# A change to a kernel

A Trainium2 kernel in Tile for eight cores. Each change is traced through the code before it is run; then its result is given, and at the end why.

## The inputs

From the reference program:

~~~python
D_MODEL = 1024
BATCH = 1
SEQ = 512
DEPTH = 2
GRID_W = 64
HEAD_DIM = 64
N_HEADS_TOTAL = D_MODEL // HEAD_DIM
A_HEADS = N_HEADS_TOTAL // 4
B_Q_HEADS = N_HEADS_TOTAL // 2
B_KV_HEADS = B_Q_HEADS // 4
C_HEADS = N_HEADS_TOTAL // 4
A_WIDTH = A_HEADS * HEAD_DIM
B_Q_WIDTH = B_Q_HEADS * HEAD_DIM
B_KV_WIDTH = B_KV_HEADS * HEAD_DIM
C_WIDTH = C_HEADS * HEAD_DIM
N_BRANCH = 3
IN_SPLIT_SIZES = (A_WIDTH, A_WIDTH, A_WIDTH, B_Q_WIDTH, B_KV_WIDTH, B_KV_WIDTH,
                  C_WIDTH, C_WIDTH, C_WIDTH, N_BRANCH * D_MODEL)
IN_WIDTH = 3 * A_WIDTH + B_Q_WIDTH + 2 * B_KV_WIDTH + 3 * C_WIDTH + N_BRANCH * D_MODEL
A_PATTERNS = ((128, 1), (512, 4), (2048, 16))
C_WIN_ROWS = 8
C_WIN_COLS = 16
Q_BLOCK = 128
ROPE_THETA = 10000.0
D_FF = 3 * D_MODEL
CONV_WIDTH = 3
EPS = 1e-6
NEG_INF = -1e30
kernel_name = 'hybrid_gated_dilated_axial_neighborhood_encoder'
_drawn_inputs = setup_float32
def setup_float32(seed: int = 0) -> dict:
    key = jax.random.key(0)
    ks = jax.random.split(key, 16)
    f32 = jnp.float32
    def nrm(k, shape, scale):
        return jax.random.normal(k, shape, f32) * scale
    kb = jax.random.split(ks[5], 3)
    w_branch = jnp.concatenate([
        nrm(kb[0], (DEPTH, A_WIDTH, D_MODEL), A_WIDTH ** -0.5),
        nrm(kb[1], (DEPTH, B_Q_WIDTH, D_MODEL), B_Q_WIDTH ** -0.5),
        nrm(kb[2], (DEPTH, C_WIDTH, D_MODEL), C_WIDTH ** -0.5)], axis=1)
    return {
        'x': nrm(ks[0], (BATCH, SEQ, D_MODEL), 1.0),
        'w_in': nrm(ks[1], (DEPTH, D_MODEL, IN_WIDTH), D_MODEL ** -0.5),
        'b_gate': nrm(ks[2], (DEPTH, N_BRANCH * D_MODEL), 0.1),
        'qk_gain': 1.0 + nrm(ks[3], (DEPTH, N_BRANCH, 2, HEAD_DIM), 0.05),
        'rel_pos_bias': nrm(ks[4], (DEPTH, C_HEADS, 2 * C_WIN_ROWS - 1, 2 * C_WIN_COLS - 1), 0.5),
        'w_branch': w_branch,
        'w_out': nrm(ks[6], (DEPTH, D_MODEL, D_MODEL), D_MODEL ** -0.5),
        'norm_mix': 1.0 + nrm(ks[7], (DEPTH, D_MODEL), 0.05),
        'norm_ffn': 1.0 + nrm(ks[8], (DEPTH, D_MODEL), 0.05),
        'w_up': nrm(ks[9], (DEPTH, D_MODEL, 2 * D_FF), D_MODEL ** -0.5),
        'conv_w': nrm(ks[10], (DEPTH, CONV_WIDTH, 2 * D_FF), CONV_WIDTH ** -0.5),
        'conv_b': nrm(ks[11], (DEPTH, 2 * D_FF), 0.02),
        'w_down': nrm(ks[12], (DEPTH, D_FF, D_MODEL), D_FF ** -0.5),
    }
def setup_float32(seed=0):
    import zlib
    import numpy as np
    out = dict(_drawn_inputs(seed))
    spreads = {}
    factors = {'b_gate': 7.395, 'qk_gain': 4.835, 'norm_mix': 3.452}
    for name, (base, spread) in spreads.items():
        noise = np.random.default_rng([zlib.crc32(name.encode()), seed]).standard_normal(out[name].shape)
        drawn = base * np.exp(spread * noise) if base else spread * noise
        out[name] = __import__('jax').numpy.asarray(drawn.astype(out[name].dtype))
    for name, factor in factors.items():
        out[name] = (out[name] * factor).astype(out[name].dtype)
    return out
def setup_inputs():
    return {k: jnp.asarray(v).astype(jnp.bfloat16) for k, v in setup_float32(0).items()}
~~~

## The kernel

This version passes the check below. Parts that the changes do not touch are left out, as marked.

~~~python
import math
import ml_dtypes
import numpy as np
import concourse.bass as bass
from concourse import mybir
F16 = mybir.dt.float16
BF = mybir.dt.bfloat16
F32 = mybir.dt.float32
ACTF = mybir.ActivationFunctionType
ALU = mybir.AluOpType
AX = mybir.AxisListType
GROUPS = [list(range(8))]
EPS = 1e-6
S = 512
NB = 896
# ... lines 16 to 26 left out
def _constants():
# ... lines 28 to 30 left out
    x = np.arange(NB)[None, :]
    rel = x - p - 384
    cnt = np.zeros((128, NB), np.int64)
# ... lines 34 to 36 left out
    ta = np.full((128, NB), -1e30)
# ... lines 38 to 40 left out
    tb = np.zeros((128, NB))
    c = np.arange(128)[:, None] % 64
    c2 = np.arange(NB)[None, :] % 64
# ... lines 44 to 46 left out
    bias = np.concatenate([np.stack([ta, tb, tcc]), np.stack([eye * s_a, eye, eye])], axis=2).astype(bf)
# ... lines 48 to 52 left out
    a2 = np.concatenate([ang(np.floor(t / 64), 32), ang(t % 64, 32)], axis=1)
    a3 = np.zeros((512, 32), np.float32)
    cs = []
    for a in (a1, a2, a3):
        a = a.astype(np.float64)
        co, si = np.cos(a), np.sin(a)
        full = np.stack([np.concatenate([co, co], 1), np.concatenate([-si, si], 1)], axis=1)
        cs.append(full.reshape(4, 128, 2, 64).transpose(1, 0, 2, 3).reshape(128, 512))
# ... lines 61 to 63 left out
    cs = np.concatenate([cs, is_c], axis=2)
    w2 = np.zeros((128, 192), np.float32)
    for u in range(2):
        for dc in range(31):
            w2[u * 31 + dc, 79 + 64 * u - dc] = 1.0
    return bias, cs, w2.astype(bf), eye.astype(bf), eye.astype(np.float16)
def kernel(tc, ins, outs):
    nc = tc.nc
    bias_np, cs_np, w2_np, eyeb_np, eyeh_np = _constants()
    bias_d = nc.inline_tensor(bias_np, name="c_bias")
    cs_d = nc.inline_tensor(cs_np, name="c_cs")
    w2_d = nc.inline_tensor(w2_np, name="c_w2")
    eyeb_d = nc.inline_tensor(eyeb_np, name="c_eyeb")
    eyeh_d = nc.inline_tensor(eyeh_np, name="c_eyeh")
    def offsets(eng):
        p = eng.partition_id()
        def step(base, deltas):
            v = None
            for at, d in deltas:
                term = (p >= at) * d
                v = term if v is None else v + term
            return eng.snap(v + base)
        o = {}
        o["p"] = p
        o["q"] = eng.snap(p * 128 + (p >= 2) * 512 + (p >= 6) * 256)
        o["k0"] = step(256, ((1, 128), (2, 896), (4, 64), (6, 448), (7, 128)))
        o["k1"] = step(320, ((1, 128), (2, 832), (4, 64), (6, 512), (7, 128)))
        o["v0"] = step(512, ((1, 128), (2, 768), (4, 64), (6, 576), (7, 128)))
        o["v1"] = step(576, ((1, 128), (2, 704), (4, 64), (6, 640), (7, 128)))
        return o
    x_in, out = ins["x"], outs[0]
    w_in = ins["w_in"]
    from contextlib import ExitStack
    with ExitStack() as es:
        wp = es.enter_context(tc.tile_pool(name="wp", bufs=1))
        ap = es.enter_context(tc.tile_pool(name="ap", bufs=1))
        wk = es.enter_context(tc.tile_pool(name="wk", bufs=2))
        psm = es.enter_context(tc.tile_pool(name="psm", bufs=1, space=bass.MemoryType.PSUM))
        def bank(i, shape, dt=F32):
            return psm.tile(shape, dt, name=f"b{i}", tag=f"b{i}")
        sy = nc.sync
# ... lines 105 to 111 stand in the diff
        xt = ap.tile([128, 4, 1024], BF, name="xt", tag="xt")
        for t in range(4):
            sy.dma_start(out=xt[:, t, :], in_=x_in[0, t * 128:(t + 1) * 128, :])
        eyeb = wp.tile([128, 128], BF, name="eyeb")
        eyeh = wp.tile([128, 128], F16, name="eyeh")
        eyef = wp.tile([128, 128], F32, name="eyef")
        nc.scalar.dma_start(out=eyeb[:], in_=eyeb_d[:, :])
        nc.scalar.dma_start(out=eyeh[:], in_=eyeh_d[:, :])
        wqkv, wg, wbr, wo, wu, wd = {}, {}, {}, {}, {}, {}
        own = so["p"] * 128
        def load_in(l):
            a = wp.tile([128, 8, 384], BF, name=f"wqkv{l}")
            src = w_in[l].rearrange("(k p) c -> p k c", p=128)
            for key, c0, n in (("q", 0, 128), ("k0", 128, 64), ("k1", 192, 64), ("v0", 256, 64), ("v1", 320, 64)):
                sy.dma_start(out=a[:, :, c0:c0 + n], in_=src[:, :, bass.ds(so[key], n)])
            wqkv[l] = a
        def load_gate(l):
            src = w_in[l].rearrange("(k p) c -> p k c", p=128)
            a = wp.tile([128, 8, 3, 128], BF, name=f"wg{l}")
            for br in range(3):
                for q in range(2):
                    sy.dma_start(out=a[:, 4 * q:4 * q + 4, br, :], in_=src[:, 4 * q:4 * q + 4, bass.ds(own + (2304 + 1024 * br), 128)])
            wg[l] = a
        def load_sq(dst, key, nm, l, k):
            a = wp.tile([128, k, 128], BF, name=f"{nm}{l}")
            src = ins[key][l].rearrange("(k p) c -> p k c", p=128)
            for q in range(2):
                sy.dma_start(out=a[:, 4 * q:4 * q + 4], in_=src[:, 4 * q:4 * q + 4, bass.ds(own, 128)])
            dst[l] = a
        def load_up(l):
            a = wp.tile([128, 8, 2, 384], BF, name=f"wu{l}")
            srcu = ins["w_up"][l].rearrange("(k p) c -> p k c", p=128)
            for g in range(2):
                for q in range(2):
                    sy.dma_start(out=a[:, 4 * q:4 * q + 4, g, :], in_=srcu[:, 4 * q:4 * q + 4, bass.ds(so["p"] * 384 + 3072 * g, 384)])
            wu[l] = a
        def load_down(l):
            a = wp.tile([128, 8, 3, 128], BF, name=f"wd{l}")
            srcd = ins["w_down"][l].rearrange("(r p i) c -> p r i c", r=8, p=128)
            for q in range(2):
# ... lines 152 to 157 stand in the diff
        load_sq(wbr, "w_branch", "wbr", 0, 8)
        load_sq(wo, "w_out", "wo", 0, 8)
        load_up(0)
        load_down(0)
        load_in(1)
        load_gate(1)
        def hold_loads(x):
            t = wk.tile([1, 2], x.dtype, name="hold", tag="hold", bufs=1)
# ... lines 166 to 174 stand in the diff
        rp = []
        def load_rp(l):
            r = wp.tile([14, 2, 2, 31], BF, name=f"rp{l}")
            srcr = ins["rel_pos_bias"][l, bass.ds(ghs, 2)]
            for u in range(2):
# ... lines 180 to 188 stand in the diff
        gp.dma_start(out=rows[10:12, :], in_=ins["norm_ffn"][:, bass.ds(gown, 128)])
        gp.dma_start(out=rows[12:18, :], in_=ins["b_gate"].rearrange("l (r c) -> (l r) c", r=3)[:, bass.ds(gown, 128)])
        gp.dma_start(out=crow[0:12, :], in_=ins["conv_w"].rearrange("l j (g c) -> (l j g) c", g=2)[:, bass.ds(gpid * 384, 384)])
# ... lines 192 to 198 stand in the diff
        nc.vector.memset(mhalf[:], -0.5)
        vecs = wp.tile([128, 10], F32, name="vecs")
        cvec = wp.tile([128, 3, 16], F32, name="cvec")
        g1v = wp.tile([128, 8], F32, name="g1v")
        def warm_pe(n, bk):
            ps = bank(bk, [128, 512])
            for _ in range(n):
                nc.tensor.matmul(ps[:], lhsT=eyeb[:], rhs=xt[:, 0, 0:512] if len(rbca) == 0 else kz[0][:], start=True, stop=True)
        def load_vecs():
            ps = bank(4, [128, 66], BF)
            nc.tensor.transpose(ps[:, 0:18], rows[:], eyeb[0:18, 0:18])
            for i in range(3):
                nc.tensor.transpose(ps[:, 18 + 16 * i:34 + 16 * i], crow[:, i::3], eyeb[0:16, 0:16])
            nc.vector.tensor_copy(vecs[:], ps[:, 8:18])
            nc.vector.tensor_copy(cvec[:], ps[:, 18:66].rearrange("p (i c) -> p i c", i=3))
            nc.vector.tensor_scalar(out=vecs[:, 4:10], in0=vecs[:, 4:10], scalar1=0.5, scalar2=None, op0=ALU.mult)
        def col(a, i):
            return a[:, i:i + 1]
        def conv_w(l, j, g, i):
            return cvec[:, i, l * 6 + j * 2 + g:l * 6 + j * 2 + g + 1]
        def conv_b(l, g, i):
            return cvec[:, i, 12 + l * 2 + g:13 + l * 2 + g]
        cosg, sing = [], []
        csv = cst[:, 0:512].rearrange("p (t a d) -> p t a d", t=4, a=2)
        def rope_tables(l):
            cg = wp.tile([128, 4, 2, 64], F32, name=f"cosg{l}", tag="cosg")
            sg = wp.tile([128, 4, 2, 64], F32, name=f"sing{l}", tag="sing")
            for qk in range(2):
                sc = 0.125 if qk == 0 else 1.0
                for dst, w, d0, s0, n in ((cg, 0, 0, 0, 64), (sg, 1, 0, 32, 32), (sg, 1, 32, 0, 32)):
                    nc.vector.scalar_tensor_tensor(
                        out=dst[:, :, qk, d0:d0 + n], in0=csv[:, :, w, d0:d0 + n], scalar=sc,
                        in1=gainb[:, l, None, qk * 64 + s0:qk * 64 + s0 + n].broadcast_to([128, 4, n]), op0=ALU.mult, op1=ALU.mult)
            cosg.append(cg)
            sing.append(sg)
        Tb = {}
        rTs = {}
        def bias_rows(l, bk):
            rT = rTs[l] = wk.tile([128, 28], BF, name="rT", tag="rT")
            nc.vector.memset(rT[:], 0.0)
# ... lines 239 to 267 stand in the diff
                dg = wk.tile([128, 128], F16, name="dg", tag="dg", bufs=4)
                nc.vector.tensor_scalar(out=dg[:], in0=eyeh[:], scalar1=rstd[:, t:t + 1], scalar2=None, op0=ALU.mult)
                dgs.append(dg)
            return dgs
        def rstd_rows(dgs, bc, bk):
            ps = bank(bk, [128, len(dgs) * 128])
            for t, dg in enumerate(dgs):
                nc.tensor.matmul(ps[:, t * 128:(t + 1) * 128], lhsT=ones_h[:], rhs=dg[:], start=True, stop=True)
            nc.scalar.copy(bc, ps[:])
        def gather(dst, src, stream=None):
            with tc.collective(replica_groups=GROUPS, shared_outs=[dst], sems=1, stream=stream) as cc:
                (r,) = cc.sems
                inc = cc.remote_dma_broadcast_einops(dst, src, remote_sem=r, repeat="R p f -> S p R f")
                cc.wait_inc(r, inc, acquire=[dst])
        def sumsq_part(xh, nm, bk):
            sq = wk.tile([128, 256], BF, name="sqb", tag="sqb")
            nc.scalar.activation(sq[:], xh, ACTF.Square)
            ps = bank(bk, [128, 2])
            for t in range(2):
                nc.tensor.matmul(ps[:, t:t + 1], lhsT=sq[:, t * 128:(t + 1) * 128], rhs=ones_b[:], start=True, stop=True)
            part = ap.tile([128, 2], F32, name=f"part{nm}")
            nc.vector.tensor_copy(part[:], ps[:])
            allp = ap.tile([128, 8, 2], F32, name=f"allp{nm}")
            gather(allp[:], part[:], stream=f"s{nm[-1]}")
            return allp
        def sumsq_total(allp, nm):
            ss = ap.tile([128, 2], F32, name=f"ss{nm}")
            nc.vector.tensor_reduce(out=ss[:], in_=allp[:].rearrange("p r t -> p t r"), axis=AX.X, op=ALU.add)
            return ss
        H = (slice(0, 256), slice(256, 512))
        rbca = {}
        kz = [ap.tile([128, 512], F16, name=f"kz{h}") for h in range(2)]
        nc.vector.memset(kz[0][:], 0.0)
        nc.vector.memset(kz[1][:], 0.0)
        vaug = ap.tile([128, 4, 2, 65], F16, name="vaug")
        nc.vector.memset(vaug[:], 1.0)
# ... lines 304 to 314 stand in the diff
        for k in range(8):
            ps = bank(k % 4, [128, 512], BF)
            for t in range(4):
                nc.tensor.transpose(ps[:, t * 128:(t + 1) * 128], xt[:, t, k * 128:(k + 1) * 128], eyeb[:])
            if k % 2 == 0:
                nc.vector.tensor_scalar(out=hT[:, k, :], in0=ps[:], scalar1=g1v[:, k:k + 1], scalar2=None, op0=ALU.mult)
# ... lines 321 to 332 stand in the diff
            qT = wk.tile([128, 512], F16, name="qT", tag="qT")
            U = {}
            def qkv_mm(t):
                ps = U["mm", t] = bank(t, [128, 512])
# ... lines 337 to 344 stand in the diff
                pv = ps[:, 0:256].rearrange("p (a h d) -> p a h d", a=2, h=2)
                t1 = U["t1", t] = wk.tile([128, 2, 2, 64], F32, name="t1", tag="t1", bufs=3)
# ... lines 347 to 361 stand in the diff
            def qkv_qk(t):
                nc.scalar.activation(vaug[:, t, :, 0:64], U["mm", t][:, 256:384].rearrange("p (h d) -> p h d", h=2), ACTF.Copy, scale=stats[t][0])
                qk = U["qk", t] = wk.tile([128, 4, 64], F16, name="qk", tag="qk")
                nc.vector.tensor_tensor(out=qk[:], in0=U["t1", t][:].rearrange("p a h d -> p (a h) d"), in1=U["rs", t][:, :, None].broadcast_to([128, 4, 64]), op=ALU.mult)
            def qkv_out(t):
                qk = U["qk", t]
                pk = bank(4, [128, 128], F16)
                pq = bank(5, [128, 128], F16)
                qf = qk[:].rearrange("p g d -> p (g d)")
                nc.tensor.transpose(pk[:], qf[:, 128:256], eyeh[:])
                nc.tensor.transpose(pq[:], qf[:, 0:128], eyeh[:])
                ts = slice(t * 128, (t + 1) * 128)
                nc.scalar.copy(kz[0][0:64, ts], pk[0:64, :])
                nc.scalar.copy(kz[1][64:128, ts], pk[64:128, :])
                nc.scalar.copy(qT[:, ts], pq[:])
            gorder = (0, 2, 1)
            gps = {}
            def gate_mm(j, lo, hi, bk):
                if lo == 0:
                    gps[j] = bank(bk, [128, 512])
# ... lines 382 to 391 stand in the diff
            for t in range(4):
# ... lines 393 to 398 stand in the diff
            qkv_qk(0)
            qkv_rope(2)
            qkv_sq(3)
            qkv_out(0)
            gate_mm(0, 0, 6, 7)
            qkv_qk(1)
            qkv_rope(3)
            qkv_out(1)
            gate_mm(0, 6, 8, 7)
# ... lines 408 to 414 stand in the diff
            if l == 1:
                hold_loads(rstds[1][0:1, 0:2])
                load_up(1)
            Tf = Tb[l]
            oall = ap.tile([128, 8, 512], F16, name="oall", tag="oall")
            def att_s(u):
                t, h = u // 2, u % 2
                ps = bank(1 + u % 2, [128, 512])
                nc.tensor.matmul(ps[:], lhsT=sid, rhs=Tf[h][:, 384 - 128 * t:896 - 128 * t], start=True, stop=False)
                nc.tensor.matmul(ps[:], lhsT=qT[:, t * 128:(t + 1) * 128], rhs=kz[h][:], start=False, stop=True)
                nm = wk.tile([128, 1], F32, name="nm", tag="nm", bufs=4)
                nc.vector.tensor_reduce(out=nm[:], in_=ps[:], axis=AX.X, op=ALU.max, negate=True)
                U["s", u] = (ps, nm)
            def att_exp(u):
                ps, nm = U["s", u]
                pr = U["p", u] = wk.tile([128, 512], F16, name="pr", tag="pr", bufs=3)
                nc.scalar.activation(pr[:], ps[:], ACTF.Exp, bias=nm[:])
            def att_t(u):
                pr = U["p", u]
                pt = bank(3 + u % 2, [128, 512], F16)
                for c in range(4):
                    nc.tensor.transpose(pt[:, c * 128:(c + 1) * 128], pr[:, c * 128:(c + 1) * 128], eyeh[:])
                pT = U["pT", u] = wk.tile([128, 512], F16, name="pT", tag="pT", bufs=3)
                nc.vector.tensor_copy(pT[:], pt[:])
            def att_pv(u):
                t, h = u // 2, u % 2
                pT = U["pT", u]
                po = bank(5 + 2 * (u % 2), [128, 65])
                for c in range(4):
                    nc.tensor.matmul(po[:], lhsT=pT[:, c * 128:(c + 1) * 128], rhs=vaug[:, c, h, :], start=(c == 0), stop=(c == 3))
                if h == 0:
                    U["o", t] = wk.tile([128, 128], F16, name="o16", tag="o16")
                rc = wk.tile([128, 1], F32, name="rc", tag="rc", bufs=4)
                nc.vector.reciprocal(rc[:], po[:, 64:65])
                nc.scalar.activation(U["o", t][:, h * 64:(h + 1) * 64], po[:, 0:64], ACTF.Copy, scale=rc[:])
            def att_o(t):
                if t % 2 == 0:
                    U["oT", t // 2] = wk.tile([128, 256], F16, name="oT", tag="oT")
# ... lines 453 to 459 stand in the diff
            att_s(0)
            att_s(1)
            rstd_rows(dgs, rbca[l][:], 3)
# ... lines 463 to 495 stand in the diff
                for t in range(4):
                    nc.tensor.transpose(ps[:, t * 128:(t + 1) * 128], xs[:, t, :], eyeb[:])
                nc.scalar.copy(xres[:], ps[:])
            spans = {0: (0, 2), 1: (2, 6), 2: (6, 8)}
            mall = ap.tile([128, 8, 512], F16, name="mall", tag="mall")
            xall = ap.tile([128, 8, 512], F16, name="xall", tag="oall")
            x1 = ap.tile([128, 512], F32, name="x1", tag="x1")
            rbf = ap.tile([128, 512], F16, name="rbf", tag="rbf")
            for hf in range(2):
                m = {}
                for j, br in enumerate(gorder):
                    ps = bank((4, 5, 7)[j] if hf == 0 else (6, 1, 2)[j], [128, 256])
                    lo, hi = spans[br]
                    for k in range(lo, hi):
                        nc.tensor.matmul(ps[:], lhsT=wbr[l][:, k, :], rhs=oall[:, k, H[hf]], start=(k == lo), stop=(k == hi - 1))
                    m[br] = wk.tile([128, 256], F16, name=f"m{br}", tag=f"m{br}")
                    nc.vector.scalar_tensor_tensor(out=m[br][:], in0=th[br][:, H[hf]], scalar=1.0, in1=ps[:], op0=ALU.add, op1=ALU.mult)
                    if br == 2:
                        nc.vector.tensor_tensor(out=m[0][:], in0=m[0][:], in1=m[2][:], op=ALU.add)
                mg = wk.tile([128, 256], F16, name="mg", tag="mg")
                nc.vector.tensor_tensor(out=mg[:], in0=m[0][:], in1=m[1][:], op=ALU.add)
                gather(mall[:, :, H[hf]], mg[:], stream=f"h{hf}")
            dgw = [wk.tile([128, 3, 128], BF, name=f"dgw{g}", tag=f"dgw{g}", bufs=1) for g in range(2)]
            def conv_diag(g):
# ... lines 520 to 533 stand in the diff
                    nc.tensor.matmul(ps[:], lhsT=wo[l][:, k, :], rhs=mall[:, k, H[hf]], start=(k == 0), stop=(k == 7))
            def x1_half(hf):
                nc.vector.scalar_tensor_tensor(out=x1[:, H[hf]], in0=pw[hf][:], scalar=0.5, in1=xres[:, H[hf]], op0=ALU.mult, op1=ALU.add)
                xg = wk.tile([128, 256], F16, name="xg", tag="xg")
                nc.vector.tensor_scalar(out=xg[:], in0=x1[:, H[hf]], scalar1=col(vecs, 2 + l), scalar2=None, op0=ALU.mult)
                return xg
            xg = x1_half(0)
            gather(xall[:, :, H[0]], xg[:], stream="h0")
            allp.append(sumsq_part(x1[:, H[0]], f"f{l}0", 6))
            xg = x1_half(1)
            warm = wk.tile([128, 1], F32, name="warm", tag="warm")
            gall = [ap.tile([128, 8, 512], F16, name=f"gall{i}", tag=("mall", "xt", "gall2")[i]) for i in range(3)]
            ups = {}
            def up_half(n, hf, k0=0, k1=8):
                i, g = n // 2, n % 2
                if hf == 0 and k0 == 0:
                    ups[n] = bank(n, [128, 512])
                for k in range(k0, k1):
                    nc.tensor.matmul(ups[n][:, H[hf]], lhsT=wu[l][:, k, g, i::3], rhs=xall[:, k, H[hf]], start=(k == 0), stop=(k == 7))
            def up_full(n):
                i, g = n // 2, n % 2
                ups[n] = bank((4, 5, 2, 3)[n - 2], [128, 512])
                for k in range(8):
# ... lines 557 to 564 stand in the diff
                nc.scalar.activation(z[:], v[:], ACTF.Copy, scale=conv_w(l, 0, g, i))
                U["up", n] = (v, a, z)
            def up_post(n):
                i, g = n // 2, n % 2
                v, a, z = U["up", n]
                nc.vector.scalar_tensor_tensor(out=a[:, 0:511], in0=v[:, 1:512], scalar=conv_w(l, 2, g, i), in1=a[:, 0:511], op0=ALU.mult, op1=ALU.add)
                nc.vector.tensor_tensor(out=a[:, 1:512], in0=a[:, 1:512], in1=z[:, 0:511], op=ALU.add)
                if g == 0:
                    ge = U["ge", i] = wk.tile([128, 512], F16, name="ge", tag="ge")
                    nc.scalar.activation(ge[:], a[:], ACTF.Gelu_apprx_tanh)
                else:
                    gv = U["gv", i] = wk.tile([128, 512], F16, name="gv", tag="gv")
                    nc.vector.tensor_tensor(out=gv[:], in0=U["ge", i][:], in1=a[:], op=ALU.mult)
                    gather(gall[i][:], gv[:], stream=f"s{i}")
            up_half(0, 0, 0, 4)
            allp.append(sumsq_part(x1[:, H[1]], f"f{l}1", 6))
            gather(xall[:, :, H[1]], xg[:], stream="h1")
            nc.scalar.activation(warm[:], x1[:, 511:512], ACTF.Gelu_apprx_tanh)
# ... lines 583 to 593 stand in the diff
                load_down(1)
                load_sq(wbr, "w_branch", "wbr", 1, 8)
# ... lines 596 to 606 stand in the diff
            up_full(5)
            def up_v(n):
                v = U["v", n] = wk.tile([128, 514], F16, name=f"vp{n}", tag=f"vp{n}", bufs=1)
                nc.vector.memset(v[:, 0:1], 0.0)
                nc.vector.memset(v[:, 513:514], 0.0)
                nc.vector.tensor_tensor(out=v[:, 1:513], in0=ups[n][:], in1=rbf[:], op=ALU.mult)
            def conv_mm(n, hf, bk):
                ps = bank(bk, [128, 256])
# ... lines 615 to 622 stand in the diff
                nc.scalar.activation(ge[:, H[hf]], ps[:], ACTF.Gelu_apprx_tanh, bias=conv_b(l, 0, 2))
            up_v(5)
            gv = U["gv", 2] = wk.tile([128, 512], F16, name="gv", tag="gv")
            for hf in range(2):
                ps = conv_mm(5, hf, 6 + hf)
                nc.vector.scalar_tensor_tensor(out=gv[:, H[hf]], in0=ps[:], scalar=conv_b(l, 1, 2), in1=ge[:, H[hf]], op0=ALU.add, op1=ALU.mult)
                gather(gall[2][:, :, H[hf]], gv[:, H[hf]], stream=f"h{hf}")
# ... lines 630 to 653 stand in the diff
            else:
                pd = [bank((4, 5, 2, 3)[t], [128, 128]) for t in range(4)]
                for t in range(4):
# ... lines 657 to 664 stand in the diff
                    nc.vector.tensor_copy(fin[:], pd[t][:])
                    gather(fall[:, t], fin[:], stream=("h0", "h1", "s0", "s1")[t])
                    sy.dma_start(out=out[0, t * 128:(t + 1) * 128, :], in_=fall[:, t].rearrange("p r c -> p (r c)"))
~~~

## The check

Each version is built for the chip and then run in the instruction-level simulator with its race detector on. The run must end, and the outputs must be finite and agree with the reference within bounds. A version can fail by a data race, a semaphore race, a deadlock, NaN or inf, wrong values, a read of memory that it has not written, or a refusal by the build. The simulator fills memory that was never written with NaN and refuses most reads of bytes that still belong to an earlier tile. Tile gives a tile its slot at its first write; tiles of one tag take their slots in the order in which the code first writes them, while other ready work may be reordered; a deadlock over slots is found when the kernel is built. The race detector takes semaphore waits and drains, with what follows from them, as order. Queue order serves between TensorE's matmuls and transposes, except in the row-tile case below; on another engine it does not order a compute instruction's write after an earlier compute instruction's read, whatever the distance. It also counts as data races, when nothing orders them, two engines on one PSUM bank and 32-partition quadrant, reads included; two matmuls from different row tiles of one tiling mode into one bank and quadrant; and two Pool instructions in which different Q7 cores both read or both write the same 16 partitions, the cores being counted from each operand's start partition. A wait on an engine's compute instruction covers its earlier compute instructions. Most reads of SBUF or PSUM bytes last written under another tensor's name are refused, padding included.

## Change 1, to the kernel above

~~~diff
--- before.py
+++ after.py
@@ -105,7 +105,6 @@
         so = offsets(sy)
         gp = nc.gpsimd
         gpid = gp.partition_id()
-        gtyp = gp.snap((gpid >= 2) * 1 + (gpid >= 6) * 1)
         ghs = gp.snap((gpid >= 7) * 2)
         E = mybir.EngineType
         es.enter_context(tc.manual_schedule(engines={E.PE, E.Activation, E.DVE, E.SP}))
@@ -152,6 +151,13 @@
                 sy.dma_start(out=a[:, 4 * q:4 * q + 4], in_=srcd[:, 4 * q:4 * q + 4])
             wd[l] = a
         load_in(0)
+        styp = sy.snap((so["p"] >= 2) * 1 + (so["p"] >= 6) * 1)
+        cst = wp.tile([128, 513], F32, name="cst")
+        tconst = wp.tile([128, 1024], BF, name="tconst")
+        gainb = wp.tile([128, 2, 128], BF, name="gainb")
+        sy.dma_start(out=cst[:], in_=cs_d[bass.ds(styp, 1), :, :].rearrange("o p f -> (o p) f"))
+        sy.dma_start(out=gainb[:], in_=ins["qk_gain"][:, bass.ds(styp, 1)].rearrange("l o a d -> o l (a d)").broadcast_to([128, 2, 128]))
+        sy.dma_start(out=tconst[:], in_=bias_d[bass.ds(styp, 1), :, :].rearrange("o p f -> (o p) f"))
         xs = ap.tile([128, 4, 128], BF, name="xs")
         sy.dma_start(out=xs[:], in_=x_in[0].rearrange("(t p) d -> p t d", p=128)[:, :, bass.ds(own, 128)])
         load_gate(0)
@@ -166,9 +172,6 @@
             sy.dma_start(out=t[:], in_=x)
         rows = wp.tile([18, 128], BF, name="rows")
         crow = wp.tile([16, 384], BF, name="crow")
-        cst = wp.tile([128, 513], F32, name="cst")
-        tconst = wp.tile([128, 1024], BF, name="tconst")
-        gainb = wp.tile([128, 2, 128], BF, name="gainb")
         w2 = wp.tile([128, 192], BF, name="w2")
         nc.scalar.dma_start(out=w2[:], in_=w2_d[:, :])
         nc.scalar.dma_start(out=rows[0:8, :], in_=ins["norm_mix"][0].rearrange("(k c) -> k c", c=128))
@@ -180,9 +183,6 @@
                 gp.dma_start(out=r[:, :, u, :], in_=srcr[:, 1 - u:15 - u, :].rearrange("h j d -> j h d"))
             rp.append(r)
         load_rp(0)
-        gp.dma_start(out=tconst[:], in_=bias_d[bass.ds(gtyp, 1), :, :].rearrange("o p f -> (o p) f"))
-        gp.dma_start(out=cst[:], in_=cs_d[bass.ds(gtyp, 1), :, :].rearrange("o p f -> (o p) f"))
-        gp.dma_start(out=gainb[:], in_=ins["qk_gain"][:, bass.ds(gtyp, 1)].rearrange("l o a d -> o l (a d)").broadcast_to([128, 2, 128]))
         load_rp(1)
         gown = gpid * 128
         gp.dma_start(out=rows[8:10, :], in_=ins["norm_mix"][:, bass.ds(gown, 128)])
@@ -192,7 +192,7 @@
         gp.dma_start(out=crow[12:16, :], in_=ins["conv_b"].rearrange("l (g c) -> (l g) c", g=2)[:, bass.ds(gpid * 384, 384)])
         nc.vector.tensor_copy(eyef[:], eyeb[:])
         ones_b = wp.tile([128, 1], BF, name="ones_b")
-        nc.vector.memset(ones_b[:], 1.0)
+        nc.vector.memset(ones_b[:], 1.0 / 1024)
         ones_h = wp.tile([128, 128], F16, name="ones_h")
         nc.vector.memset(ones_h[:], 1.0)
         mhalf = wp.tile([128, 4], F32, name="mhalf")
@@ -239,29 +239,30 @@
             ps = bank(bk, [62, 28], BF)
             for h in range(2):
                 nc.tensor.transpose(ps[:, h * 14:(h + 1) * 14], rp[l][:, h].rearrange("j u d -> j (u d)"), eyeb[0:14, 0:14])
-            nc.vector.tensor_copy(rT[0:62, :], ps[:])
-        def bias_step(l, cb, bk):
+            nc.vector.tensor_scalar(out=rT[0:62, :], in0=ps[:], scalar1=cst[0:62, 512:513], scalar2=None, op0=ALU.mult)
+        bps = {}
+        def bias_onehot(l, cb, bk):
+            ps = bps[l, cb] = bank(bk, [128, 512])
+            for c in range(16):
+                cc_ = cb * 16 + c
+                nc.tensor.matmul(ps[:, c * 28:(c + 1) * 28], lhsT=w2[:, 64 - cc_:192 - cc_], rhs=rTs[l][:], start=True, stop=False)
+        def bias_const(l, cb):
             if cb == 0:
                 T = wp.tile([128, 2, 14, 64], BF, name=f"T{l}")
                 Tb[l] = [T[:, h].rearrange("p j c -> p (j c)") for h in range(2)]
-            tv = tconst[:, 0:NB].rearrange("p (j c) -> p j c", c=64)
-            ps = bank(bk, [128, 512])
-            for c in range(16):
-                cc_ = cb * 16 + c
-                nc.tensor.matmul(ps[:, c * 28:(c + 1) * 28], lhsT=w2[:, 64 - cc_:192 - cc_], rhs=rTs[l][:], start=True, stop=True)
-            pv = ps[:, 0:448].rearrange("p (c h j) -> p h j c", c=16, h=2)
-            for h in range(2):
-                nc.vector.scalar_tensor_tensor(
-                    out=Tb[l][h].rearrange("p (j c) -> p j c", c=64)[:, :, cb * 16:(cb + 1) * 16], in0=pv[:, h], scalar=cst[:, 512:513],
-                    in1=tv[:, :, cb * 16:(cb + 1) * 16], op0=ALU.mult, op1=ALU.add)
+                Tb[l, "all"] = T
+            ps = bps[l, cb]
+            tv = tconst[:, 0:NB].rearrange("p (j c) -> p c j", c=64)[:, cb * 16:(cb + 1) * 16, None, :].broadcast_to([128, 16, 2, 14])
+            nc.tensor.matmul(ps[:, 0:448], lhsT=eyeb[:], rhs=tv, start=False, stop=True)
+            nc.scalar.copy(Tb[l, "all"][:, :, :, cb * 16:(cb + 1) * 16], ps[:, 0:448].rearrange("p (c h j) -> p h j c", c=16, h=2))
         def rstd_from(ss, nm, n=4):
-            ms = ap.tile([128, n], F32, name=f"ms{nm}")
-            nc.vector.tensor_scalar(out=ms[:], in0=ss, scalar1=1.0 / 1024, scalar2=EPS, op0=ALU.mult, op1=ALU.add)
             rstd = ap.tile([128, n], F32, name=f"rstd{nm}")
-            gp.tensor_tensor(out=rstd[:], in0=ms[:], in1=mhalf[:, 0:n], op=ALU.pow)
+            gp.tensor_scalar(out=rstd[:], in0=ss, scalar1=EPS, scalar2=-0.5, op0=ALU.add, op1=ALU.pow)
+            return rstd
+        def ee_from(ss, nm, n=4):
             ee = ap.tile([128, n], F32, name=f"ee{nm}")
-            nc.vector.tensor_scalar(out=ee[:], in0=ms[:], scalar1=EPS, scalar2=None, op0=ALU.mult)
-            return rstd, ee
+            nc.vector.tensor_scalar(out=ee[:], in0=ss, scalar1=EPS, scalar2=EPS * EPS, op0=ALU.mult, op1=ALU.add)
+            return ee
         def rstd_diag(rstd, n):
             dgs = []
             for t in range(n):
@@ -304,11 +305,10 @@
         ps = bank(7, [128, 8], BF)
         nc.tensor.transpose(ps[:], rows[0:8, :], eyeb[0:8, 0:8])
         nc.vector.tensor_copy(g1v[:], ps[:])
-        bias_rows(0, 6)
         ss0 = ap.tile([128, 4], F32, name="ss0")
         def square_x(t):
             junk = wk.tile([128, 1024], BF, name="junk", tag="junk", bufs=1)
-            nc.scalar.activation(junk[:], xt[:, t, :], ACTF.Square, accum_out=ss0[:, t:t + 1])
+            nc.scalar.activation(junk[:], xt[:, t, :], ACTF.Square, scale=1.0 / 32, accum_out=ss0[:, t:t + 1])
         for t in range(3):
             square_x(t)
         hT = ap.tile([128, 8, 512], F16, name="hT0", tag="hT")
@@ -321,12 +321,13 @@
             else:
                 nc.scalar.activation(hT[:, k, :], ps[:], ACTF.Copy, scale=g1v[:, k:k + 1])
         square_x(3)
+        rstd = rstd_from(ss0[:], "a0")
+        ee = ee_from(ss0[:], "a0")
+        rope_tables(0)
+        bias_rows(0, 7)
         for cb in range(4):
-            bias_step(0, cb, 4 + cb)
-        rope_tables(0)
-        rstd, ee = rstd_from(ss0[:], "a0")
+            bias_onehot(0, cb, 4 + cb)
         stats = [(rstd[:, t:t + 1], ee[:, t:t + 1]) for t in range(4)]
-        warm_pe(4, 0)
         sid = tconst[:, NB:NB + 128]
         xres = None
         for l in range(2):
@@ -337,8 +338,14 @@
                 for k in range(8):
                     nc.tensor.matmul(ps[:, 0:384], lhsT=hT[:, k, t * 128:(t + 1) * 128], rhs=wqkv[l][:, k, :], start=(k == 0), stop=(k == 7))
             def qkv_sq(t):
+                s4 = U["s4", t] = wk.tile([128, 4], F32, name="s4", tag="s4", bufs=3)
                 sq = U["sq", t] = wk.tile([128, 256], F32, name="sq", tag="sq", bufs=3)
-                nc.scalar.activation(sq[:], U["mm", t][:, 0:256], ACTF.Square)
+                if t % 2 == 0:
+                    nc.scalar.activation(sq[:], U["mm", t][:, 0:256], ACTF.Square, scale=0.125)
+                else:
+                    for g in range(4):
+                        gs = slice(g * 64, (g + 1) * 64)
+                        nc.scalar.activation(sq[:, gs], U["mm", t][:, gs], ACTF.Square, scale=0.125, accum_out=s4[:, g:g + 1])
             def qkv_rope(t):
                 ee_t = stats[t][1]
                 ps = U["mm", t]
@@ -347,15 +354,15 @@
                 t2 = wk.tile([128, 2, 2, 64], F32, name="t2", tag="t2", bufs=3)
                 def tab(x, lo, hi):
                     return x[:, t, :, None, lo:hi].broadcast_to([128, 2, 2, hi - lo])
-                s4 = wk.tile([128, 4], F32, name="s4", tag="s4")
-                nc.vector.tensor_reduce(out=s4[:], in_=U["sq", t][:].rearrange("p (g d) -> p g d", g=4), axis=AX.X, op=ALU.add)
+                s4 = U["s4", t]
+                if t % 2 == 0:
+                    nc.vector.tensor_reduce(out=s4[:], in_=U["sq", t][:].rearrange("p (g d) -> p g d", g=4), axis=AX.X, op=ALU.add)
                 nc.vector.tensor_tensor(out=t2[:, :, :, 0:32], in0=pv[:, :, :, 32:64], in1=tab(sing[l], 0, 32), op=ALU.mult)
-                nc.vector.tensor_scalar(out=s4[:], in0=s4[:], scalar1=1.0 / 64, scalar2=ee_t, op0=ALU.mult, op1=ALU.add)
                 nc.vector.tensor_tensor(out=t2[:, :, :, 32:64], in0=pv[:, :, :, 0:32], in1=tab(sing[l], 32, 64), op=ALU.mult)
                 nc.vector.tensor_tensor(out=t1[:], in0=pv, in1=tab(cosg[l], 0, 64), op=ALU.mult)
                 rs = U["rs", t] = wk.tile([128, 4], F32, name="rs", tag="rs", bufs=3)
-                gp.tensor_tensor(out=rs[:], in0=s4[:], in1=mhalf[:], op=ALU.pow)
-                if t % 2 == 0:
+                gp.tensor_scalar(out=rs[:], in0=s4[:], scalar1=ee_t, scalar2=-0.5, op0=ALU.add, op1=ALU.pow)
+                if t < 3:
                     gp.tensor_tensor(out=t1[:], in0=t1[:], in1=t2[:], op=ALU.add)
                 else:
                     nc.vector.tensor_tensor(out=t1[:], in0=t1[:], in1=t2[:], op=ALU.add)
@@ -382,10 +389,12 @@
                 for k in range(lo, hi):
                     nc.tensor.matmul(gps[j][:], lhsT=wg[l][:, k, gorder[j], :], rhs=hT[:, k, :], start=(k == 0), stop=(k == 7))
             th = {}
-            def gate_out(j):
+            def gate_mul(j):
+                gl = U["gl", j] = wk.tile([128, 512], F16, name="gl", tag="gl", bufs=3)
+                nc.vector.tensor_tensor(out=gl[:], in0=gps[j][:], in1=rbca[l][:], op=ALU.mult)
+            def gate_tanh(j):
                 br = gorder[j]
-                gl = wk.tile([128, 512], F16, name="gl", tag="gl")
-                nc.vector.tensor_tensor(out=gl[:], in0=gps[j][:], in1=rbca[l][:], op=ALU.mult)
+                gl = U["gl", j]
                 a = ap.tile([128, 512], F16, name=f"th{br}")
                 nc.scalar.activation(a[:], gl[:], ACTF.Tanh, bias=col(vecs, 4 + 3 * l + br), scale=0.5)
                 th[br] = a
@@ -393,6 +402,9 @@
                 qkv_mm(t)
             qkv_sq(0)
             qkv_sq(1)
+            if l == 0:
+                for cb in range(4):
+                    bias_const(0, cb)
             qkv_rope(0)
             qkv_sq(2)
             qkv_rope(1)
@@ -408,7 +420,6 @@
             gate_mm(1, 0, 4, 6)
             qkv_qk(2)
             qkv_out(2)
-            gate_mm(1, 4, 8, 6)
             qkv_qk(3)
             qkv_out(3)
             dgs = rstd_diag(rstd, 4) if l == 0 else rstd_diag(rstds[0], 2) + rstd_diag(rstds[1], 2)
@@ -453,7 +464,7 @@
                 oT = U["oT", t // 2]
                 pt = bank((5, 7, 3, 4)[t], [128, 128], F16)
                 nc.tensor.transpose(pt[:], U["o", t][:], eyeh[:])
-                nc.vector.tensor_copy(oT[:, (t % 2) * 128:(t % 2) * 128 + 128], pt[:])
+                (nc.vector.tensor_copy if t < 2 else nc.scalar.copy)(oT[:, (t % 2) * 128:(t % 2) * 128 + 128], pt[:])
                 if t % 2 == 1:
                     gather(oall[:, :, H[t // 2]], oT[:], stream=f"h{t // 2}")
             rbca[l] = ap.tile([128, 512], F16, name=f"rbca{l}", tag="rbca")
@@ -463,33 +474,32 @@
             if l == 0:
                 load_vecs()
                 bias_rows(1, 5)
-            gate_mm(2, 0, 4, 0)
             att_exp(0)
             att_exp(1)
-            gate_out(0)
+            gate_mul(0)
+            gate_tanh(0)
             for u in range(6):
                 att_s(u + 2)
                 att_exp(u + 2)
                 if u >= 1:
                     att_pv(u - 1)
                 att_t(u)
-                if u < 4:
-                    gate_mm(2, 4 + u, 5 + u, 0)
-                else:
+                for j in ((4,), (5,), (6,), (7,), (8, 9), (10, 11))[u]:
+                    gate_mm(1 + j // 8, j % 8, j % 8 + 1, (6, 0)[j // 8])
+                if u >= 4:
                     att_o(u - 4)
             att_t(6)
             att_pv(5)
             att_t(7)
             att_pv(6)
             att_pv(7)
+            gate_mm(2, 4, 8, 0)
+            gate_mul(1)
             att_o(2)
             att_o(3)
-            gate_out(1)
-            if l == 0:
-                bias_step(1, 0, 1)
-            gate_out(2)
-            if l == 0:
-                bias_step(1, 1, 2)
+            gate_mul(2)
+            gate_tanh(1)
+            gate_tanh(2)
             if l == 0:
                 xres = ap.tile([128, 512], F32, name="xres0")
                 ps = bank(3, [128, 512], BF)
@@ -520,14 +530,13 @@
                 for j in range(3):
                     nc.vector.tensor_scalar(out=dgw[g][:, j, :], in0=eyeb[:], scalar1=conv_w(l, j, g, 2), scalar2=None, op0=ALU.mult)
             if l == 0:
-                bias_step(1, 2, 4)
-                bias_step(1, 3, 5)
+                for cb, bk in enumerate((4, 5, 7, 6)):
+                    bias_onehot(1, cb, bk)
+                    bias_const(1, cb)
             else:
                 warm_pe(4, 7)
             allp, pw = [], []
             for hf in range(2):
-                if hf == 1:
-                    warm_pe(2, 7)
                 ps = bank((3, 0)[hf], [128, 256])
                 pw.append(ps)
                 for k in range(8):
@@ -557,8 +566,11 @@
                     nc.tensor.matmul(ups[n][:], lhsT=wu[l][:, k, g, i::3], rhs=xall[:, k, :], start=(k == 0), stop=(k == 7))
             def up_pre(n):
                 i, g = n // 2, n % 2
-                v = wk.tile([128, 512], F16, name="uv", tag="uv", bufs=3)
-                nc.vector.tensor_tensor(out=v[:], in0=ups[n][:], in1=rbf[:], op=ALU.mult)
+                if n < 2:
+                    v = uv[n]
+                else:
+                    v = wk.tile([128, 512], F16, name="uv", tag="uv", bufs=3)
+                    nc.vector.tensor_tensor(out=v[:], in0=ups[n][:], in1=rbf[:], op=ALU.mult)
                 a = wk.tile([128, 512], F16, name="acc", tag="acc", bufs=4)
                 nc.scalar.activation(a[:], v[:], ACTF.Identity, bias=conv_b(l, g, i), scale=conv_w(l, 1, g, i))
                 z = wk.tile([128, 512], F16, name="uz", tag="uz", bufs=3)
@@ -583,11 +595,19 @@
             up_half(0, 0, 4, 8)
             up_half(1, 0)
             up_half(0, 1)
-            for hf in range(2):
+            def rbf_half(hf):
                 ssf = sumsq_total(allp[hf], f"f{l}{hf}")
-                rf, _ = rstd_from(ssf[:], f"f{l}{hf}", n=2)
+                rf = rstd_from(ssf[:], f"f{l}{hf}", n=2)
                 conv_diag(hf)
                 rstd_rows(rstd_diag(rf, 2), rbf[:, H[hf]], 6 + hf)
+            uv = [wk.tile([128, 512], F16, name="uv", tag="uv", bufs=3) for _ in range(2)]
+            def uv_half(n, hf):
+                nc.vector.tensor_tensor(out=uv[n][:, H[hf]], in0=ups[n][:, H[hf]], in1=rbf[:, H[hf]], op=ALU.mult)
+            rbf_half(0)
+            uv_half(0, 0)
+            uv_half(1, 0)
+            rbf_half(1)
+            uv_half(0, 1)
             up_half(1, 1)
             if l == 0:
                 hold_loads(rbf[0:1, 510:512])
@@ -596,11 +616,12 @@
                 load_sq(wo, "w_out", "wo", 1, 8)
             up_pre(0)
             up_full(2)
+            uv_half(1, 1)
             up_pre(1)
             up_post(0)
             up_full(3)
+            up_post(1)
             up_pre(2)
-            up_post(1)
             up_full(4)
             up_pre(3)
             up_post(2)
@@ -615,8 +636,17 @@
                 for j in range(3):
                     nc.tensor.matmul(ps[:], lhsT=dgw[n - 4][:, j, :], rhs=U["v", n][:, 256 * hf + j:256 * hf + j + 256], start=(j == 0), stop=(j == 2))
                 return ps
+            def down0(i, hf):
+                for r in range(8):
+                    nc.tensor.matmul(pd[hf][:], lhsT=wd[l][:, r, i, :], rhs=gall[i][:, r, H[hf]], start=(i == 0 and r == 0), stop=(i == 2 and r == 7))
+            def down1(i, t):
+                for r in range(8):
+                    nc.tensor.matmul(pd[t][:], lhsT=gall[i][:, r, t * 128:(t + 1) * 128], rhs=wd[l][:, r, i, :], start=False, stop=(i == 2 and r == 7))
+            up_post(3)
+            if l == 0:
+                pd = [bank((4, 5)[hf], [128, 256]) for hf in range(2)]
+                down0(0, 0)
             up_v(4)
-            up_post(3)
             ge = U["ge", 2] = wk.tile([128, 512], F16, name="ge", tag="ge")
             for hf in range(2):
                 ps = conv_mm(4, hf, hf)
@@ -630,24 +660,24 @@
             nc.scalar.activation(warm[:], U["gv", 2][:, 0:1], ACTF.Exp)
             if l == 0:
                 rope_tables(1)
-                pd = [bank(hf, [128, 256]) for hf in range(2)]
                 hT = ap.tile([128, 8, 512], F16, name="hT1", tag="hT")
                 x2 = ap.tile([128, 512], F32, name="x2")
-                for i in range(3):
+                down0(0, 1)
+                for i in (1, 2):
                     for hf in range(2):
-                        for r in range(8):
-                            nc.tensor.matmul(pd[hf][:], lhsT=wd[l][:, r, i, :], rhs=gall[i][:, r, H[hf]], start=(i == 0 and r == 0), stop=(i == 2 and r == 7))
+                        down0(i, hf)
                 rstds, stats, allp = [], [], []
                 for hf in range(2):
                     nc.vector.tensor_tensor(out=x2[:, H[hf]], in0=pd[hf][:], in1=x1[:, H[hf]], op=ALU.add)
                     xg = wk.tile([128, 256], F16, name="xg", tag="xg")
                     nc.vector.tensor_scalar(out=xg[:], in0=x2[:, H[hf]], scalar1=col(vecs, 1), scalar2=None, op0=ALU.mult)
                     gather(hT[:, :, H[hf]], xg[:], stream=f"h{hf}")
-                    allp.append(sumsq_part(x2[:, H[hf]], f"x2{hf}", 4 + hf))
+                    allp.append(sumsq_part(x2[:, H[hf]], f"x2{hf}", hf))
                 warm_pe(3, 6)
                 for hf in range(2):
                     ss2 = sumsq_total(allp[hf], f"x2{hf}")
-                    rr, e2 = rstd_from(ss2[:], f"x2{hf}", n=2)
+                    rr = rstd_from(ss2[:], f"x2{hf}", n=2)
+                    e2 = ee_from(ss2[:], f"x2{hf}", n=2)
                     rstds.append(rr)
                     stats += [(rr[:, t:t + 1], e2[:, t:t + 1]) for t in range(2)]
                 xres = x2
@@ -657,8 +687,7 @@
                     nc.tensor.matmul(pd[t][:], lhsT=x1[:, t * 128:(t + 1) * 128], rhs=eyef[:], start=True, stop=False)
                 for i in range(3):
                     for t in range(4):
-                        for r in range(8):
-                            nc.tensor.matmul(pd[t][:], lhsT=gall[i][:, r, t * 128:(t + 1) * 128], rhs=wd[l][:, r, i, :], start=False, stop=(i == 2 and r == 7))
+                        down1(i, t)
                 fall = ap.tile([128, 4, 8, 128], BF, name="fall", tag="xt")
                 for t in range(4):
                     fin = wk.tile([128, 128], BF, name="fin", tag="fin", bufs=4)
~~~

### Trace

1. Hunks in order.
- `gtyp` goes and `styp` comes. The `cst`, `tconst` and `gainb` loads move from the Pool queue to SP.
- `ones_b` becomes 1/1024.
- `bias_rows` scales rT by `cst[0:62, 512:513]`. `bias_step` splits into `bias_onehot` (16 matmuls of 28 columns in one bank) and `bias_const` (one 448-column matmul, then a ScalarE copy to T).
- `rstd_from` becomes one Pool `tensor_scalar`, and `ee_from` is new.
- `square_x` gains scale 1/32. Layer 0 setup is reordered over banks 4 to 7.
- `qkv_sq` fills s4 (bufs=3) by `accum_out` for odd t. `qkv_rope` sends the t1 add to Pool for t<3.
- The gate is split into `gate_mul` and `gate_tanh` (gl bufs=3), with gate 1 in bank 6 and gate 2 in bank 0.
- `att_o` copies on ScalarE for t≥2. Layer 1 bias uses banks 4, 5, 7, 6. One `warm_pe` goes.
- uv halves are computed early, `up_post(1)` moves, `down0`/`down1` appear, pd moves to banks 4 and 5, and sumsq to banks 0 and 1.

2. Moved loads. `styp = sy.snap(...)` uses `so["p"]`, the SP partition id, on the queue that issues the three DMAs. The tiles keep their names and shapes, and their printed readers come after the loads in the code. No printed use of `gtyp` remains. Closed.

3. Scaling of means. `square_x` with scale 1/32 gives x²/1024. The matmul against `ones_b` at 1/1024, exact in bf16, gives the same factor for the later sums. Then (ss+EPS)^-0.5 equals the old rstd, and ss·EPS+EPS² equals EPS·(ss+EPS), the old ee. The scale 0.125 squares to 1/64, replacing the removed `1.0 / 64`. The Pool `tensor_scalar` instructions read SBUF only (ss0, s4, ee). Closed.

4. s4 slots. First writes run t=1 (ScalarE in `qkv_sq(1)`), t=0 (VectorE in `qkv_rope(0)`), t=2 (`qkv_rope(2)`), t=3 (`qkv_sq(3)`). The fourth needs a slot freed by one of these: the last reader of t=0 is the Pool op in `qkv_rope(0)` and that of t=1 the Pool op in `qkv_rope(1)`, both earlier in code. For odd t the four `accum_out` columns cover all of s4. No cycle.

5. The bias group, cb=0 in layer 0, bank 4. The lines are `lhsT=w2[:, 64 - cc_:192 - cc_], rhs=rTs[l][:], start=True, stop=False` over c in 0..15, and later `rhs=tv, start=False, stop=True` over `ps[:, 0:448]`.
Does every one-hot slice still carry a set written-bit when the constant arrives? The Trainium skill's PSUM page states that a first matmul clears the bits of the whole 2 KiB bank in the quadrants it writes, not just its own columns, while the data stays.
- c=0: clears the bank, writes columns 0..27, sets those bits.
- c=1: clears the bank again, including 0..27, then sets 28..55.
- c=8: afterwards only 224..251 are set.
- c=15: clears all again and sets 420..447 only.
Between these and `bias_const(0, 0)` the printed PE work is `qkv_mm` in banks 0 to 3, so bank 4 keeps that state.
The constant matmul therefore adds only at 420..447. On 0..419 the bit is clear, so it overwrites the one-hot result with the constant. The old code had `start=True, stop=True` with no later accumulation, so cleared bits cost nothing there.

6. What is lost. T receives tconst plus the relative bias only for c = 15 of each 16, which is grid columns 15, 31, 47 and 63. At the other 60 of 64 columns the relative bias is absent. Layer 1 runs the same loop, so both layers lose it.
The scalar `cst[:, 512:513]` comes from the `is_c` column, so the one-hot term presumably matters only for the neighbourhood heads (styp = 2, cores 6 and 7). There `rel_pos_bias` has scale 0.5 and shifts the logits inside the window. The result is finite: overwriting leaves the constant table, whose -1e30 mask entries are unchanged. All 448 columns are written by the last matmul, so the copy meets no unwritten bytes.

7. How large is it? The gain factor of 4.835 on both q and k makes logits of spread about 23, so many softmax rows are dominated by one key and ignore a shift of 0.5. Rows with two near-equal top keys move by roughly a tenth in probability. That touches four of sixteen heads and one of three gated branches, in two layers, giving an output error of perhaps a few per cent. The bounds are not printed, so some chance remains that they absorb it.

8. Bias operands. tv is [128, 16, 2, 14] with element steps 1, 0, 64, three free dims, 448 columns in one bank, and both operands bf16. The c, h, j order matches the one-hot columns c·28 + h·14 + j. The ScalarE copy reads PSUM and writes SBUF. Legal.

9. Gates. `gate_mm(1, 0, 4, 6)` starts bank 6, and j=4..7 supply k 4 to 7 there. j=8..11 give gate 2 k 0 to 3 in bank 0, then `gate_mm(2, 4, 8, 0)` finishes. The attention banks are 1, 2, 3, 4, 5 and 7, so no second start touches bank 6 or 0 mid-group. `gate_mul` follows the last k in both cases. Closed.

10. uv and the up halves. ups[0] and ups[1] hold two halves in one bank, but H[0] is complete before H[1] starts, so the clear costs nothing. VectorE reads and PE writes of one bank are ordered by Tile. uv has three slots; `up_pre(3)` takes the slot of uv[0], whose last reader `up_post(0)` precedes it. Closed.

11. Down. Banks 4 and 5 held ups[2] and ups[3], consumed in `up_pre(2)` and `up_pre(3)` before `down0(0, 0)`. Each hf has its own bank and a single start at i=0, r=0. The early `down0(0, 0)` waits for the gather of gall[0], sent in `up_post(1)`, which needs no later PE work. Banks 0 and 1 for sumsq follow the readers of `conv_mm(4)`. No cycle.

12. Weighing. Steps 2 to 4 and 8 to 11 close. Step 5 stands on every schedule: on the chip fifteen of sixteen one-hot slices are overwritten, with no error raised. The forecast is finite but wrong values from the lost relative-position bias; the only doubt is whether the tolerance hides it.

Verdict before the run: it gives wrong values (chance of passing: 14 in 100).

### Result

The version was refused by the build.

~~~text
AssertionError: tensor_scalar on nc.gpsimd: op0=add and op1=pow must each be one of bypass, add, subtract, mult, max, min, is_equal, is_gt, is_ge, is_le, is_lt, the Pool engine's TENSOR_SCALAR op set (neuron-cc: NCC_IXCG966 "Instruction engine check failed (Pool)"; a bit-vector op pair is a Vector-engine-only form there, NCC_IBIR766). not_equal and the bit-vector ops run on nc.vector.tensor_scalar; divide, pow, mod and abs_max on neither engine's tensor_scalar
~~~

## Trying a fix

The build refuses `tensor_scalar` on `nc.gpsimd` with `op0=add`, `op1=pow`: `pow` is outside the Pool set it lists, and it runs on neither engine's `tensor_scalar`. `rstd_from` writes that pair with EPS and -0.5; `qkv_rope` repeats it with `ee_t`. Both replaced `gp.tensor_tensor` against `mhalf`, a form the passing kernel builds. Step 3 checked only arithmetic and memory. A repair needs the sum in a legal instruction before that power. VectorE supplies it, as before, keeping the new scaling; moving the single instruction to VectorE would leave `pow` refused. Step 5 also names a fault the refusal hides: each one-hot `start=True` clears the bank's bits, so the constant overwrites columns 0 to 419. Opening the group only at c=0 cures it in both layers.

~~~diff
--- before.py
+++ after.py
@@ -246,5 +246,5 @@
             for c in range(16):
                 cc_ = cb * 16 + c
-                nc.tensor.matmul(ps[:, c * 28:(c + 1) * 28], lhsT=w2[:, 64 - cc_:192 - cc_], rhs=rTs[l][:], start=True, stop=False)
+                nc.tensor.matmul(ps[:, c * 28:(c + 1) * 28], lhsT=w2[:, 64 - cc_:192 - cc_], rhs=rTs[l][:], start=(c == 0), stop=False)
         def bias_const(l, cb):
             if cb == 0:
@@ -258,5 +258,7 @@
         def rstd_from(ss, nm, n=4):
             rstd = ap.tile([128, n], F32, name=f"rstd{nm}")
-            gp.tensor_scalar(out=rstd[:], in0=ss, scalar1=EPS, scalar2=-0.5, op0=ALU.add, op1=ALU.pow)
+            ms = ap.tile([128, n], F32, name=f"ms{nm}")
+            nc.vector.tensor_scalar(out=ms[:], in0=ss, scalar1=EPS, scalar2=None, op0=ALU.add)
+            gp.tensor_tensor(out=rstd[:], in0=ms[:], in1=mhalf[:, 0:n], op=ALU.pow)
             return rstd
         def ee_from(ss, nm, n=4):
@@ -362,5 +364,6 @@
                 nc.vector.tensor_tensor(out=t1[:], in0=pv, in1=tab(cosg[l], 0, 64), op=ALU.mult)
                 rs = U["rs", t] = wk.tile([128, 4], F32, name="rs", tag="rs", bufs=3)
-                gp.tensor_scalar(out=rs[:], in0=s4[:], scalar1=ee_t, scalar2=-0.5, op0=ALU.add, op1=ALU.pow)
+                nc.vector.tensor_scalar(out=s4[:], in0=s4[:], scalar1=ee_t, scalar2=None, op0=ALU.add)
+                gp.tensor_tensor(out=rs[:], in0=s4[:], in1=mhalf[:], op=ALU.pow)
                 if t < 3:
                     gp.tensor_tensor(out=t1[:], in0=t1[:], in1=t2[:], op=ALU.add)
~~~

Both powers return to the Pool form that built before, and each added sum is an ordinary VectorE instruction on SBUF. The `ms` tiles are those of the old kernel. With one start per bank, slices c=1 to 15 find clear bits and overwrite, then the constant adds on all 448 columns. The refusal came before the run, so a race, a slot deadlock or another refused form in the large reordering may still show. Chance of passing: 76 in 100.

The patched version passed the check.

The run confirms that the patched version builds and passes the check; it was not run on a chip. The patch cures the refusal at both printed places. It gives up the fused Pool instruction: each power again waits for a VectorE add. By the message's list that add could also have stayed on Pool as a single op. The `start=(c == 0)` hunk was tested only together with the others, so it is not proven alone.

## Why change 1 failed

A Pool `tensor_scalar` takes both of its ops from a fixed list, and a power is not on it. The rule comes from the build's message. Before the change these lines were protected because the power was a `gp.tensor_tensor` against a tile filled by `nc.vector.memset(mhalf[:], -0.5)`. The first call reached in program order is likely the one for `"a0"`; the message does not name it.

On a chip. The build refuses this version, so no program exists and nothing reaches a chip.

The trace in hindsight. Step 3 went wrong. It closed with "The Pool `tensor_scalar` instructions read SBUF only (ss0, s4, ee)", which tests the memory of the operands and not the legality of the ops. The removed lines gave a warning: they used `tensor_tensor` with `mhalf`, and the only ops of a printed `tensor_scalar` before the change are `mult` and `add`. That raises the question; the exact op list appears only in the message.

Steps 5 and 6 describe a second fault by the PSUM page's rule, and the patched version does not have it. Its effect alone was not run, and the few per cent of step 7 is an estimate. Step 12 ranked it first although a build refusal precedes any value, and it counted step 3 among the steps that close.

Two smaller slips did not bear on the result. Step 1 says that one `warm_pe` goes, but the diff removes two calls, `warm_pe(4, 0)` and `warm_pe(2, 7)`. Step 5 names only `qkv_mm` between the bank 4 slices and `bias_const(0, 0)`, but the one-hot matmuls for cb = 1 to 3 also run there, in banks 5 to 7; bank 4 is still untouched.

On a chip. The build refuses this version, so no program exists and nothing reaches a chip.

To carry over. When a change gives an instruction a new op or fuses two ops into one, such as a power into a Pool `tensor_scalar`, check that each op is allowed for that instruction on that engine, not only that the operands lie in legal memory; a removed workaround such as a constant exponent tile is a cue to ask why it existed.
